# A change to a kernel

A Trainium2 kernel in raw Bass. Each change is traced through the code before it is run; then its result is given, and at the end why.

## The inputs

From the reference program:

~~~python
D_MODEL = 1024
BATCH = 1
SEQ = 1024
DEPTH = 1
CHUNK = 64
MIX_WIDTH = D_MODEL
CONV_WIDTH = MIX_WIDTH // 2
CONV_KERNEL = 31
HGRN_WIDTH = MIX_WIDTH - CONV_WIDTH
HGRN_HEAD_DIM = 128
HGRN_HEADS = HGRN_WIDTH // HGRN_HEAD_DIM
IN_WIDTH = 2 * CONV_WIDTH + 4 * HGRN_WIDTH
D_FF = -(-8 * D_MODEL // (3 * 256)) * 256
N_MOD = 6
EPS = 1e-6
kernel_name = "hymba_conformer_hgrn2_adaln_block"
_drawn_inputs = setup_inputs
def setup_inputs(seed: int = 0) -> dict:
    key = jax.random.key(seed)
    ks = jax.random.split(key, 20)
    nrm = lambda k, shape, s: jax.random.normal(k, shape, jnp.float32) * s
    gain = lambda k, shape: 1.0 + nrm(k, shape, 0.05)
    return {
        "x": nrm(ks[0], (BATCH, SEQ, D_MODEL), 1.0),
        "c": nrm(ks[1], (BATCH, D_MODEL), 1.0),
        "w_ada": nrm(ks[2], (DEPTH, D_MODEL, N_MOD * D_MODEL), D_MODEL ** -0.5),
        "b_ada": nrm(ks[3], (DEPTH, N_MOD * D_MODEL), 0.02),
        "g_pre_mix": gain(ks[4], (DEPTH, D_MODEL)),
        "g_post_mix": gain(ks[5], (DEPTH, D_MODEL)),
        "w_in": nrm(ks[6], (DEPTH, D_MODEL, IN_WIDTH), D_MODEL ** -0.5),
        "conv_w": nrm(ks[7], (DEPTH, CONV_KERNEL, CONV_WIDTH), CONV_KERNEL ** -0.5),
        "conv_b": nrm(ks[8], (DEPTH, CONV_WIDTH), 0.02),
        "conv_ln_g": gain(ks[9], (DEPTH, CONV_WIDTH)),
        "conv_ln_b": nrm(ks[10], (DEPTH, CONV_WIDTH), 0.02),
        "hgrn_lower_bounds": nrm(ks[11], (DEPTH, HGRN_WIDTH), 0.1),
        "hgrn_norm_g": gain(ks[12], (DEPTH, HGRN_HEAD_DIM)),
        "w_out": nrm(ks[13], (DEPTH, MIX_WIDTH, D_MODEL), MIX_WIDTH ** -0.5),
        "g_pre_ffn": gain(ks[14], (DEPTH, D_MODEL)),
        "g_post_ffn": gain(ks[15], (DEPTH, D_MODEL)),
        "w_ffn_in": nrm(ks[16], (DEPTH, D_MODEL, 2 * D_FF), D_MODEL ** -0.5),
        "w_ffn_out": nrm(ks[17], (DEPTH, D_FF, D_MODEL), D_FF ** -0.5),
    }
def setup_inputs(seed=0):
    import zlib
    import numpy as np
    out = dict(_drawn_inputs(seed))
    spreads = {}
    factors = {'conv_b': 6.503, 'conv_ln_g': 2.985, 'conv_ln_b': 8.0, 'hgrn_norm_g': 3.073}
    for name, (base, spread) in spreads.items():
        noise = np.random.default_rng([zlib.crc32(name.encode()), seed]).standard_normal(out[name].shape)
        drawn = base * np.exp(spread * noise) if base else spread * noise
        out[name] = __import__('jax').numpy.asarray(drawn.astype(out[name].dtype))
    for name, factor in factors.items():
        out[name] = (out[name] * factor).astype(out[name].dtype)
    return out
~~~

## The kernel

This version passes the check below. Parts that the changes do not touch are left out, as marked.

~~~python
from contextlib import ExitStack
import concourse.bass as bass
from concourse import mybir
F32 = mybir.dt.float32
F32R = mybir.dt.float32r
BF16 = mybir.dt.bfloat16
I32 = mybir.dt.int32
ALU = mybir.AluOpType
ACT = mybir.ActivationFunctionType
AX_X = mybir.AxisListType.X
ds = bass.ds
P = 128
D = 1024
S = 1024
KT = D // P
TT = S // P
HALF = 512
CHUNK = 64
TAPS = 31
HEADS = 4
# ... lines 21 to 23 left out
D_FF = FFT * P
EPS = 1e-6
LEVELS = [64, 32, 16, 8, 4, 2]
RAW = 2
WS = 3
N_IN = 6 * 4
N_OUT = KT
N_FFN = 3 * FFT
# ... lines 32 to 45 stand in the diff
LN_DVE = 3 * CT
class Tally:
    def __init__(self, eng, sem):
        self.eng, self.sem, self.base, self.turn, self.per, self.n = eng, sem, 0, 0, 0, 0
    def done(self, instruction):
        instruction.then_inc(self.sem, 1)
        self.n += 1
    def wait(self, behind=0):
        self.eng.wait_ge(self.sem, self.base + self.turn * self.per + self.n - behind)
    def last(self):
        return self.sem, self.base + self.turn * self.per + self.n
    def enter(self, turn, per):
        self.base, self.turn, self.per, self.n = self.base + self.n, turn, per, 0
    def leave(self, turns):
        assert self.n == self.per, (self.n, self.per)
        self.base, self.turn, self.per, self.n = self.base + self.per * turns, 0, 0, 0
def build(nc, t_in, out):
# ... lines 63 to 69 left out
    y_spill = nc.dram_tensor("conv_spill", [P, CT, S], F32).ap()
    og_spill = nc.dram_tensor("og_spill", [P, HEADS, S], F32).ap()
    ctx = ExitStack()
    with ctx:
        def sem(name):
            return ctx.enter_context(nc.semaphore(name))
        def group(specs):
            made = []
            with ExitStack() as place:
                for name, shape, dt in specs:
                    made.append(place.enter_context(nc.sbuf_tensor(name, shape, dt)))
# ... lines 81 to 83 left out
        ident = keep("ident", [P, P])
        ones = keep("ones", [P, P])
        masks = keep("masks", [P, len(LEVELS), P])
        scan_keep = keep("scan_keep", [P, S], BF16)
# ... lines 88 to 95 left out
        lb_tmp = keep("lb_tmp", [P, 5, HEADS])
        one_less_lb = keep("one_less_lb", [P, HEADS])
        log_one_less_lb = keep("log_one_less_lb", [P, HEADS])
# ... lines 99 to 107 left out
        xr, dd, ee, qe, kd, kc, kdt, vc = group([
# ... lines 109 to 113 left out
        hb_hi = keep("hb_hi", [P, 4, S], F32R)
        hb_lo = keep("hb_lo", [P, 4, S], F32R)
# ... lines 116 to 123 left out
        _, pmat, state, ogc, mixf, eb, sq, on = group([
# ... lines 125 to 137 left out
        def bank(i):
            return pair[i // 2][:, (i % 2) * HALF:(i % 2 + 1) * HALF]
# ... lines 140 to 165 left out
        u_evac = sem("u_evac")
        ada_loaded = [sem(f"ada_loaded{i}") for i in range(2)]
        ada_used = sem("ada_used")
        modt_summed = sem("modt_summed")
        modt_ready = sem("modt_ready")
        z_log = sem("z_log")
        tap_done = sem("tap_done")
# ... lines 173 to 179 left out
        at_pool_f, at_pool_b = sem("at_pool_f"), sem("at_pool_b")
        at_act_f, at_act_b = sem("at_act_f"), sem("at_act_b")
        at_dve_f, at_dve_b = sem("at_dve_f"), sem("at_dve_b")
        at_pe_f, at_pe_b = sem("at_pe_f"), sem("at_pe_b")
# ... lines 184 to 199 left out
        uhi_ready = sem("uhi_ready")
        u_ready = sem("u_ready")
        down_ready = sem("down_ready")
        y_added = sem("y_added")
        yt_zero = sem("yt_zero")
        out_stored = sem("out_stored")
        def after(order, turn, name):
            return turn * len(order) + (len(order) - order[::-1].index(name))
        lists = {at_pool_f: POOL_F, at_pool_b: POOL_B, at_act_f: ACT_F, at_act_b: ACT_B,
                 at_dve_f: DVE_F, at_dve_b: DVE_B, at_pe_f: PE_F, at_pe_b: PE_B}
        def event(s_, turn, name):
            return s_, after(lists[s_], turn, name) + (CREDIT if s_ is at_pool_b else 0)
        class Signals:
            def __init__(self, s_):
                self.s_, self.given = s_, []
            def __call__(self, name, i_):
                i_.then_inc(self.s_, 1)
                self.given.append(name)
            def close(self):
                assert self.given == lists[self.s_], self.given
        def attention_steps(eng, step):
            step(0, None, 0)
            with eng.Fori(1, TT - 2, 2) as i:
                step(i, i + (-1), 1)
                step(i + 1, i, 0)
            step(TT - 1, TT - 2, 1)
            step(None, TT - 1, 0)
        OUT_K = [4, 5, 6, 7, 0, 1, 2, 3]
        def turn_group(g):
            return g % KT, g // KT
# ... lines 230 to 236 stand in the diff
        def apart(eng, *waits):
            for s_, n in waits:
                eng.wait_ge(s_, n)
            eng.sem_inc(passed, 1)
        block = ctx.enter_context(nc.Block())
        @block.sync
        def _(sp):
            a = lambda t, n: t.rearrange("l (r c) -> (l r) c", c=P)
# ... lines 245 to 253 left out
            def load(g, src, ready):
                if ready is not None:
                    apart(sp, (w_split, ready))
# ... lines 257 to 259 left out
            def in_tile(base, t):
                return w_in_d[:, :, ds(t * P + base * P, P)]
            def in_round(t, first):
                for j, base in enumerate((4, 0, 12, 8, 20, 16)):
                    load(j, in_tile(base, t), None if first and j < RAW else t * 6 + (j - 1))
# ... lines 265 to 270 left out
            sp.wait_ge(og_stored, 16 * HEADS + 16 * CREDIT)
            sp.wait_ge(v_ready, HEADS + CREDIT)
            for par in range(2):
                sp.dma_start(ogc[:, par], og_spill[:, :, par * P:(par + 1) * P]).then_inc(ogc_loaded[par], 16)
            with sp.Fori(2, TT - 1, 2) as c:
                for par in range(2):
                    apart(sp, event(at_dve_b, c + (par - 2), "MIX"))
                    sp.dma_start(ogc[:, par], og_spill[:, :, ds(c * P + par * P, P)]).then_inc(ogc_loaded[par], 16)
            sp.wait_ge(*event(at_pool_b, TT - 1, "LO"))
            sp.wait_ge(y_stored, 16 * CT + 16 * CREDIT)
# ... lines 281 to 288 left out
            def ffn_round(bk, last):
# ... lines 290 to 307 left out
        def _(pool):
            me = Tally(pool, pool_self)
            me.done(pool.memset(ident[:, :], 0.0))
# ... lines 311 to 313 left out
            pool.affine_select(out=ident[:, :], in_=ident[:, :], compare_op=ALU.not_equal, fill=1.0, base=0,
                               pattern=[[-1, P]], channel_multiplier=1).then_inc(consts_ready, 1)
            for n, size in enumerate(LEVELS):
# ... lines 317 to 327 left out
            def split(j, loads, free, to=None):
                apart(pool, (raw_loaded[j % RAW], loads), *([(w_used, free)] if free is not None else []))
                hi, lo = to if to is not None else (w_hi[:, j % WS, :], w_lo[:, j % WS, :])
# ... lines 331 to 333 left out
                pool.tensor_tensor(lo, src, hi, ALU.subtract).then_inc(w_split, 1)
            for j in range(6):
                split(j, 16 * (j // RAW + 1), None if j < WS else j - WS + 1)
            def split_rounds(first, turns):
                r0 = first // 6
# ... lines 339 to 343 left out
            def split_some(first, last):
                for g in range(first, last):
# ... lines 346 to 351 left out
            pool.wait_ge(modt_summed, HEADS)
            me.done(pool.memset(pmat[:, :, :, :], 0.0))
            me.wait()
            pool.memset(state[:, 0, :, :], 0.0).then_inc(at_clear, 1)
            pool.wait_ge(b_ready, HEADS)
            pool.wait_ge(w_used, N_IN)
            def step(i, back, par):
# ... lines 359 to 398 stand in the diff
                split_apart(n)
            G0 = N_IN + N_OUT
            for g in range(G0, G0 + WS):
                split(g % 6, 16 * (g // RAW + 1), G0)
            pool.memset(yt[:, :, :], 0.0).then_inc(yt_zero, 1)
            first = -(-(G0 + WS) // 6) * 6
            split_some(G0 + WS, first)
            split_rounds(first, (N_CHUNKS - first) // 6)
            split_some(N_CHUNKS - N_CHUNKS % 6, N_CHUNKS)
            for i in range(TT - 1):
                pool.wait_ge(tail_read, TT + i + 1)
                pool.tensor_tensor(x1[:, i, :], x1[:, i, :], tail_tmp[:, i % 2, :], ALU.add).then_inc(tail_done, 1)
        @block.scalar
        def _(act):
            me = Tally(act, act_self)
            for s_ in (og_evac, vt_evac, v_ready):
                act.sem_inc(s_, CREDIT)
            for s_ in (og_stored, y_stored):
                act.sem_inc(s_, 16 * CREDIT)
            def root_mean_square(src, junk, col, which, count):
                me.done(act.activation(junk, src, ACT.Square, accum_out=ss[:, which, col:col + 1]))
                me.wait()
                return act.activation(rs[:, which, col:col + 1], ss[:, which, col:col + 1], ACT.Sqrt,
                                      scale=1.0 / count, bias=EPS)
# ... lines 423 to 426 left out
            act.activation(lb_tmp[:, 1, :], lb_tmp[:, 0, :], ACT.Exp).then_inc(cond_ready, 1)
# ... lines 428 to 435 left out
            def hi_parts(call, full, groups):
                for g in groups:
                    kt, half = turn_group(g)
                    act.wait_ge(full_ready, 16 * call + g + 1)
                    dst = (ha_hi if kt < 4 else hb_hi)[:, kt % 4, half * HALF:(half + 1) * HALF]
                    act.activation(dst, full[:, g % 2, :], ACT.Copy).then_inc(hi_ready, 1)
            hi_parts(0, full0, range(16))
            act.wait_ge(h_ready, 16)
            with act.Fori(0, 4) as t:
                me.enter(t, 3)
                def ada_loads(js):
                    for j in js:
                        act.wait_ge(ada_used, t * KT + max(0, j - 1) + CREDIT)
                        act.dma_start(ada[:, j % 2, :], w_ada_d[:, j, ds(t * D + 2 * D, D)]
# ... lines 450 to 452 left out
                act.wait_ge(u_evac, t + CREDIT)
                act.activation(sg[:, :], pair[0][:, :], ACT.Sigmoid).then_inc(gate_sig, 1)
                ada_loads(range(5, KT))
                apart(act, (w_used, t * 6 + 3))
                me.done(act.activation(k[:, t, :], pair[0][:, :], ACT.Sigmoid, scale=-1.0))
                me.done(act.activation(b[:, t, :], pair[0][:, :], ACT.Abs))
                apart(act, me.last())
                me.done(act.activation(b[:, t, :], b[:, t, :], ACT.Exp, scale=-1.0))
                apart(act, me.last())
                act.activation(b[:, t, :], b[:, t, :], ACT.Ln, bias=1.0).then_inc(z_log, 1)
                apart(act, (w_used, t * 6 + 4))
                act.activation(q[:, t, :], pair[1][:, :], ACT.Silu).then_inc(q_evac, 1)
                act.wait_ge(w_used, t * 6 + 5)
                act.wait_ge(og_stored, t * 16 + 16 * CREDIT)
                act.activation(ogt[:, :], pair[0][:, :], ACT.Silu).then_inc(og_evac, 1)
                act.wait_ge(og_evac, t + 1 + CREDIT)
                act.dma_start(og_spill[:, t, :], ogt[:, :]).then_inc(og_stored, 16)
                act.wait_ge(w_used, t * 6 + 6)
                act.activation(vt[:, :], pair[1][:, :], ACT.Copy).then_inc(vt_evac, 1)
                apart(act, (v_turned, t + 1))
                act.activation(v[:, :, ds(t * P, P)], pair[2][:, :].rearrange("s (c n) -> s c n", n=P),
                               ACT.Copy).then_inc(v_ready, 1)
                act.wait_ge(tap_done, t * 2 * TAPS + 2 * TAPS + CREDIT)
                act.dma_start(y_spill[:, t, :], y[:, :]).then_inc(y_stored, 16)
# ... lines 477 to 482 stand in the diff
                    signal = Signals(at_act_f)
                    cols = ds(i * P, P)
                    if not first:
# ... lines 486 to 526 stand in the diff
                if t >= 2:
                    act.wait_ge(ln_pe, 1 + t - 1)
                act.activation(ln_sq[:, t % 2, :], y4[:, t, :], ACT.Square).then_inc(ln_act, 1)
            act.wait_ge(ln_pe, 1 + CT)
            me.done(act.activation(ln_rs[:, :], pair[1][:, :], ACT.Ln, scale=1.0 / (CT * P), bias=EPS))
            me.wait()
            act.activation(ln_rs[:, :], ln_rs[:, :], ACT.Exp, scale=-0.5).then_inc(ln_act, 1)
            for t in range(CT):
                act.wait_ge(ln_dve, CT + t + 1 + max(0, t - 1))
                act.activation(ln_f[:, t % 2, :], y4[:, t, :], ACT.Silu, scale=vec[:, ROW_LNG + t:ROW_LNG + t + 1],
                               bias=vec[:, ROW_LNB + t:ROW_LNB + t + 1]).then_inc(ln_act, 1)
                act.wait_ge(ln_act, CT + 1 + 2 * t + 1)
                act.activation(ha_hi[:, t, :], ln_f[:, t % 2, :], ACT.Copy).then_inc(ln_act, 1)
# ... lines 540 to 552 left out
            def silu_gate(e, used, first=False):
                act.wait_ge(w_used, used)
                if not first:
                    act.wait_ge(ufull_ready, e)
                act.activation(gate[:, :], pair[0][:, :], ACT.Silu).then_inc(gate_silu, 1)
            def u_hi_part(e, slot):
                act.wait_ge(ufull_ready, e + 1)
                act.activation(u_hi[:, slot, :], ufull[:, :], ACT.Copy).then_inc(uhi_ready, 1)
            act.wait_ge(h_ready, 32)
            silu_gate(0, F0 + 1, first=True)
# ... lines 563 to 568 left out
                u_hi_part(bk * 2 + 2, 0)
            silu_gate(FFT - 1, 6 * (FB - 1) + F0 + 3)
            u_hi_part(FFT - 1, 1)
            for i in range(TT):
                act.wait_ge(y_added, (FB - 1) * TT + i + 1 + CREDIT)
                if i >= 2:
                    act.wait_ge(tail_done, TT + i - 1)
                tail_norm(yt[:, i, :], i % 2, i)
        @block.vector
        def _(dve):
            me = Tally(dve, dve_self)
            for s_ in (tap_done, ada_used, modt_ready, y_added, u_evac):
                dve.sem_inc(s_, CREDIT)
            me.done(dve.memset(scan_keep[:, :], 1.0))
            me.wait()
            me.done(dve.memset(scan_keep[:, 0:S:CHUNK], 0.0))
            dve.wait_ge(vec_turned, 1)
            dve.tensor_copy(vec[:, :], pair[3][:, 0:ROWS]).then_inc(vec_ready, 1)
            me.done(dve.tensor_copy(conv_w_col[:, :], pair[3][:, P:P + TAPS * CT]))
            dve.wait_ge(vec_ready, 1)
            lbv = vec[:, ROW_LB:ROW_LB + HEADS]
            dve.tensor_tensor(lb_tmp[:, 0, :], lbv, lbv, ALU.subtract).then_inc(vec_ready, 1)
            dve.wait_ge(cond_ready, 2)
            me.done(dve.reciprocal(lb_tmp[:, 2, :], lb_tmp[:, 1, :]))
            me.wait()
            me.done(dve.tensor_tensor(lb_tmp[:, 3, :], lb_tmp[:, 1, :], lb_tmp[:, 2, :], ALU.mult))
            me.wait()
            me.done(dve.tensor_tensor(lb_tmp[:, 2, :], lb_tmp[:, 3, :], lb_tmp[:, 3, :], ALU.subtract))
            me.wait()
            dve.tensor_scalar(one_less_lb[:, :], lb_tmp[:, 2, :], -1.0, 1.0, ALU.mult, ALU.add).then_inc(vec_ready, 1)
            def normalise(dst, src, col, which):
                me.done(dve.reciprocal(rs[:, which, col:col + 1], rs[:, which, col:col + 1]))
                me.wait()
                return dve.tensor_scalar(dst, src, rs[:, which, col:col + 1], None, ALU.mult)
            for kt in range(KT):
                dve.wait_ge(ada0_loaded[kt % 3], 16 * (kt // 3 + 1))
                if kt == 0:
                    dve.wait_ge(cond_ready, 1)
                    i_ = dve.tensor_scalar(acc0[:, :], ada0[:, 0, :], cond[:, 0:1], None, ALU.mult)
                else:
                    dve.wait_ge(ada0_used, kt)
                    i_ = dve.scalar_tensor_tensor(out=acc0[:, :], in0=ada0[:, kt % 3, :], scalar=cond[:, kt:kt + 1],
                                                  in1=acc0[:, :], op0=ALU.mult, op1=ALU.add)
# ... lines 612 to 615 left out
            me.done(dve.tensor_tensor(mod[:, 0:16], pair[3][:, 256:272], vec[:, ROW_BADA:ROW_BADA + 16], ALU.add))
            me.wait()
            dve.scalar_tensor_tensor(out=gs[:, 0, :], in0=mod[:, 8:16], scalar=1.0,
                                     in1=vec[:, ROW_GPRE1:ROW_GPRE1 + KT], op0=ALU.add, op1=ALU.mult).then_inc(mod_ready, 1)
            dve.wait_ge(mod_ready, 1)
            def modulate(call, full, shift, groups):
                def lo(g):
                    kt, half = turn_group(g)
                    dve.wait_ge(hi_ready, 16 * call + g + 1)
                    cols = slice(half * HALF, (half + 1) * HALF)
                    hi = (ha_hi if kt < 4 else hb_hi)[:, kt % 4, cols]
                    dve.tensor_tensor((ha_lo if kt < 4 else hb_lo)[:, kt % 4, cols], full[:, g % 2, :], hi,
                                      ALU.subtract).then_inc(h_ready, 1)
                for g in groups:
# ... lines 630 to 633 left out
                    dve.tensor_scalar(full[:, g % 2, :], bank(4 * call + g % 4), gs[:, call, kt:kt + 1],
                                      mod[:, shift + kt:shift + kt + 1], ALU.mult, ALU.add).then_inc(full_ready, 1)
# ... lines 636 to 643 left out
            with dve.Fori(0, 4) as t:
                me.enter(t, IN_DVE)
                dve.wait_ge(tap_done, t * 2 * TAPS + CREDIT)
# ... lines 647 to 651 left out
                for j in range(KT):
# ... lines 653 to 655 left out
                    else:
                        dve.wait_ge(ada_used, t * KT + j + CREDIT)
                        i_ = dve.scalar_tensor_tensor(out=acc[:, :], in0=ada[:, j % 2, :], scalar=cond[:, j:j + 1],
                                                      in1=acc[:, :], op0=ALU.mult, op1=ALU.add)
                    i_.then_inc(ada_used, 1)
# ... lines 661 to 663 left out
                dve.tensor_tensor(u[:, TAPS - 1:], sg[:, :], pair[1][:, :], ALU.mult).then_inc(u_evac, 1)
                dve.wait_ge(u_evac, t + 1 + CREDIT)
                dve.wait_ge(y_stored, t * 16 + 16 * CREDIT)
                def taps(lo, hi):
                    for j in range(lo, hi):
                        for h in range(2):
# ... lines 670 to 673 left out
                            else:
                                dve.wait_ge(tap_done, t * 2 * TAPS + (2 * j + h - 1) + CREDIT)
                                i_ = dve.scalar_tensor_tensor(out=dst, in0=src, scalar=tile_w[:, j:j + 1], in1=dst,
                                                              op0=ALU.mult, op1=ALU.add)
                            i_.then_inc(tap_done, 1)
                taps(0, 11)
                dve.wait_ge(z_log, t + 1)
                dve.scalar_tensor_tensor(out=b[:, t, :], in0=pair[0][:, :], scalar=0.0, in1=b[:, t, :],
                                         op0=ALU.min, op1=ALU.subtract).then_inc(z_evac, 1)
                dve.wait_ge(z_evac, t + 1)
                me.done(dve.tensor_scalar(b[:, t, :], b[:, t, :], lb_tmp[:, 0, 0:1], None, ALU.add))
                me.done(dve.tensor_scalar(k[:, t, :], k[:, t, :], tile_cols[:, 1:2], None, ALU.mult))
                me.wait()
                dve.tensor_tensor_scan(b[:, t, :], scan_keep[:, :], b[:, t, :], 0.0, ALU.mult, ALU.add).then_inc(b_ready, 1)
                taps(11, TAPS)
                dve.wait_ge(modt_summed, t + 1)
                dve.tensor_tensor(mod[:, ds(t * KT + 16, KT)], pair[3][:, 288:288 + KT],
                                  vec[:, ds(t * KT + (ROW_BADA + 16), KT)], ALU.add).then_inc(modt_ready, 1)
            me.leave(4)
            dve.wait_ge(modt_ready, 4 + CREDIT)
            dve.scalar_tensor_tensor(out=gs[:, 1, :], in0=mod[:, 32:40], scalar=1.0,
                                     in1=vec[:, ROW_GPRE2:ROW_GPRE2 + KT], op0=ALU.add, op1=ALU.mult).then_inc(mod_ready, 1)
            dve.tensor_tensor(gg[:, 0, :], mod[:, 16:24], vec[:, ROW_GPOST1:ROW_GPOST1 + KT], ALU.mult).then_inc(mod_ready, 1)
            dve.tensor_tensor(gg[:, 1, :], mod[:, 40:48], vec[:, ROW_GPOST2:ROW_GPOST2 + KT], ALU.mult).then_inc(mod_ready, 1)
            me.wait()
            dve.wait_ge(w_used, N_IN)
            dve.wait_ge(v_ready, HEADS + CREDIT)
            dve.wait_ge(b_ready, HEADS)
            dve.wait_ge(consts_ready, 3)
            dve.wait_ge(at_clear, 1)
            def step(i, back, par):
                def on_front(s_, name):
                    dve.wait_ge(*event(s_, i, name))
                if i is not None:
                    signal = Signals(at_dve_f)
                    cols = ds(i * P, P)
                if back is not None:
                    signal_b = Signals(at_dve_b)
                def scaled(n):
                    if i is None:
                        return
                    on_front(at_act_f, f"E{n}")
                    ev, xv, kv, qv = (w.rearrange("p h (g s c) -> p h g s c", s=2, c=LEVELS[n] // 2)
                                      for w in (ee[:, n % 3], xr[:, n % 3], k[:, :, cols], q[:, :, cols]))
                    signal(f"XL{n}", dve.tensor_tensor(xv[:, :, :, 0, :], kv[:, :, :, 0, :], ev[:, :, :, 0, :], ALU.mult))
                    signal(f"X{n}", dve.tensor_tensor(xv[:, :, :, 1, :], qv[:, :, :, 1, :], ev[:, :, :, 1, :], ALU.mult))
                def place(n):
                    if i is None:
                        return
                    waits = [event(at_pe_f, i, f"S{n}" if n >= 0 else "DIAG")]
                    if n >= 0:
                        waits.append(event(at_dve_f, i, f"P{n - 1}" if n else "PD"))
                    apart(dve, *waits)
                    mask = masks[:, n, :] if n >= 0 else ident[:, :]
# ... lines 728 to 775 stand in the diff
            dve.tensor_copy(ggb[:, :], pair[3][:, :]).then_inc(ggb_ready, 1)
            dve.wait_ge(ln_pe, 1)
            for t in range(CT):
                dve.scalar_tensor_tensor(out=y4[:, t, :], in0=pair[0][:, :], scalar=-1.0 / (CT * P), in1=y4[:, t, :],
                                         op0=ALU.mult, op1=ALU.add).then_inc(ln_dve, 1)
            dve.wait_ge(ln_act, CT + 1)
            def ln_lo(t):
                dve.wait_ge(ln_act, CT + 1 + 2 * (t + 1))
                dve.tensor_tensor(ha_lo[:, t, :], ln_f[:, t % 2, :], ha_hi[:, t, :], ALU.subtract).then_inc(ln_dve, 1)
            for t in range(CT):
                dve.tensor_tensor(y4[:, t, :], y4[:, t, :], ln_rs[:, :], ALU.mult).then_inc(ln_dve, 1)
# ... lines 787 to 789 left out
            def scaled_product(i, src, slot, count):
# ... lines 791 to 793 left out
                dve.scalar_tensor_tensor(out=tail_tmp[:, slot, :], in0=src, scalar=rs[:, 1, i:i + 1], in1=ggb[:, :],
                                         op0=ALU.mult, op1=ALU.mult).then_inc(tail_read, 1)
            def residual(i):
                scaled_product(i, out_pair(i)[:, :], 1, i + 1)
                dve.wait_ge(tail_read, i + 1)
                dve.tensor_tensor(x1[:, i, :], x1[:, i, :], tail_tmp[:, 1, :], ALU.add).then_inc(tail_done, 1)
# ... lines 800 to 813 left out
            def u_full(e, used, first=False):
                dve.wait_ge(gate_silu, e + 1)
                dve.wait_ge(w_used, used)
                if not first:
                    dve.wait_ge(u_ready, e)
                dve.tensor_tensor(ufull[:, :], gate[:, :], pair[1][:, :], ALU.mult).then_inc(ufull_ready, 1)
            def u_low(e, slot):
                dve.wait_ge(uhi_ready, e + 1)
                dve.tensor_tensor(u_lo[:, slot, :], ufull[:, :], u_hi[:, slot, :], ALU.subtract).then_inc(u_ready, 1)
            def add_tile(bk, i, used):
# ... lines 824 to 827 left out
                dve.tensor_tensor(yt[:, i, :], yt[:, i, :], pair[2 + i % 2][:, :], ALU.add).then_inc(y_added, 1)
# ... lines 829 to 855 left out
        def _(pe):
# ... lines 857 to 859 left out
            pe.transpose(pair[3][:, P:P + TAPS * CT], rows_b[:, :], ident[0:TAPS * CT, 0:TAPS * CT]).then_inc(vec_turned, 1)
# ... lines 861 to 867 left out
            def turn_tiles(call, src, groups):
                for g in groups:
# ... lines 870 to 872 left out
                    for i in range(4):
                        tile = 4 * half + i
                        pe.wait_ge(xs_ready, TT * call + tile + 1)
                        i_ = pe.transpose(bank(4 * call + g % 4)[:, i * P:(i + 1) * P],
                                          src[:, tile % src.shape[1], kt * P:(kt + 1) * P], ident[:, :])
                    i_.then_inc(turned, 1)
            turn_tiles(0, x0, range(16))
            def split_product(dst, slot, w_cols, x_hi, x_lo, first, last):
                wh, wl = w_hi[:, slot, w_cols], w_lo[:, slot, w_cols]
                steps = [(wh, x_hi), (wh, x_lo), (wl, x_hi)]
                for s_, (w, x) in enumerate(steps):
                    for half in range(2):
                        cols = slice(half * HALF, (half + 1) * HALF)
                        i_ = pe.matmul(dst[:, cols], w, x[:, cols], start=first and s_ == 0, stop=last and s_ == 2)
                return i_
            def project(dst, slot):
                for kt in range(KT):
                    hi, lo = (ha_hi, ha_lo) if kt < 4 else (hb_hi, hb_lo)
                    i_ = split_product(dst, slot, slice(kt * P, (kt + 1) * P), hi[:, kt % 4, :], lo[:, kt % 4, :],
# ... lines 892 to 894 left out
            with pe.Fori(0, 4) as t:
                free = [(og_evac, t + CREDIT), (vt_evac, t + CREDIT), (gate_sig, t + 1), (u_evac, t + 1 + CREDIT), (z_evac, t + 1), (q_evac, t + 1)]
                for j in range(6):
# ... lines 898 to 900 left out
                    if j == 2:
                        pe.wait_ge(ada_used, t * KT + KT + CREDIT)
                        pe.wait_ge(modt_ready, t + CREDIT)
                        column_sums(acc, pair[3][:, 288:288 + KT], KT).then_inc(modt_summed, 1)
                pe.wait_ge(vt_evac, t + 1 + CREDIT)
                pe.wait_ge(v_ready, t + CREDIT)
                for c in range(TT):
                    i_ = pe.transpose(pair[2][:, c * P:(c + 1) * P], vt[:, c * P:(c + 1) * P], ident[:, :])
                i_.then_inc(v_turned, 1)
            pe.wait_ge(modt_ready, 4 + CREDIT)
            pe.wait_ge(v_ready, 4 + CREDIT)
# ... lines 912 to 919 stand in the diff
                    for h in range(HEADS):
                        o = bank(5)[:, h * P:(h + 1) * P]
                        pe.matmul(o, pmat[:, bp, h, :], vc[:, bp, h, :], start=True, stop=False, skip_group_check=True)
                        for j in range(2):
                            rows = slice(j * CHUNK, (j + 1) * CHUNK)
# ... lines 925 to 966 stand in the diff
            def gg_rows(call, dst):
                for n in range(KT):
                    i_ = pe.matmul(dst[:, n * P:(n + 1) * P], gg[:, call, n:n + 1].to_broadcast([P, P]), ident[:, :],
                                   start=True, stop=True)
                i_.then_inc(ggb_pe, 1)
            pe.wait_ge(mod_ready, 4)
            pe.wait_ge(*event(at_pool_b, TT - 1, "LO"))
            gg_rows(0, pair[3])
            def token_product(dst, x_hi, x_lo, wh, wl, first, last):
                for s_, (x, w) in enumerate([(x_hi, wh), (x_hi, wl), (x_lo, wh)]):
                    for half in range(2):
                        cols = slice(half * HALF, (half + 1) * HALF)
                        i_ = pe.matmul(dst[:, cols], x, w[:, cols], start=first and s_ == 0, stop=last and s_ == 2)
                return i_
            def out_tile(i, steps):
                tokens = slice(i * P, (i + 1) * P)
                for n in steps:
# ... lines 984 to 986 left out
                    hi, lo = (ha_hi, ha_lo) if kt < 4 else (hb_hi, hb_lo)
# ... lines 988 to 994 left out
            for t in range(CT):
                for half in range(2):
                    cols = slice(half * HALF, (half + 1) * HALF)
                    i_ = pe.matmul(pair[0][:, cols], ones[:, :], y4[:, t, cols], start=t == 0, stop=t == CT - 1)
            i_.then_inc(ln_pe, 1)
            out_tile(0, range(4))
            for t in range(CT):
                pe.wait_ge(ln_act, t + 1)
                for half in range(2):
                    cols = slice(half * HALF, (half + 1) * HALF)
                    i_ = pe.matmul(pair[1][:, cols], ones[:, :], ln_sq[:, t % 2, cols], start=t == 0, stop=t == CT - 1)
# ... lines 1006 to 1027 left out
            def down(bk, need, slot):
                pe.wait_ge(w_split, need + 2)
                pe.wait_ge(u_ready, bk * 2 + 2)
                for i in range(TT):
                    pe.wait_ge(y_added, bk * TT + max(0, i - 1) + CREDIT)
# ... lines 1033 to 1069 left out
~~~

## The check

Each version is built for the chip and then run in the instruction-level simulator with its race detector on. The run must end, and the outputs must be finite and agree with the reference within bounds. A version can fail by a data race, a semaphore race, a deadlock, NaN or inf, wrong values, a read of memory that it has not written, or a refusal by the build. The simulator fills memory that was never written with NaN and refuses most reads of bytes that still belong to an earlier tile.

## Change 1, to the kernel above

~~~diff
--- before.py
+++ after.py
@@ -32,14 +32,14 @@
 N_CHUNKS = N_IN + N_OUT + N_FFN
 ROW_C, ROW_GPRE1, ROW_GPOST1, ROW_GPRE2, ROW_GPOST2 = 0, 8, 16, 24, 32
 ROW_BADA, ROW_CB, ROW_LNG, ROW_LNB, ROW_LB, ROW_NG, ROWS = 40, 88, 92, 96, 100, 104, 105
-POOL_F = ["DKD", "D0", "KD", "QE", "D1", "D2", "D3", "D4", "D5"]
+POOL_F = ["D0", "D1", "DKD", "KD", "QE", "D2", "D3", "D4", "D5"]
 POOL_B = ["LO"]
-ACT_F = ["KC", "VC", "EKD", "EB", "EL0", "E0", "EL1", "E1", "KDT", "EL2", "E2", "EL3", "E3", "EL4", "E4", "EL5", "E5"]
+ACT_F = ["KC", "VC", "EL0", "E0", "EL1", "E1", "EKD", "EB", "EL2", "E2", "KDT", "EL3", "E3", "EL4", "E4", "EL5", "E5"]
 ACT_B = ["SQ", "LN", "RSTD", "HI"]
-DVE_F = ["XL0", "X0", "XL1", "X1", "PD", "P0", "XL2", "X2", "P1", "XL3", "X3", "P2", "XL4", "X4", "P3",
-         "XL5", "X5", "P4"] + ["ST1"] * 4 + ["ST0"] * 4 + ["P5"]
+DVE_F = ["XL0", "X0", "XL1", "X1", "PD", "XL2", "X2", "P0", "P1", "XL3", "X3", "P2", "XL4", "X4",
+         "P3", "XL5", "X5"] + ["ST1"] * 4 + ["P4"] + ["ST0"] * 4 + ["P5"]
 DVE_B = ["SS", "ON", "MIX"]
-PE_F = ["KDT", "DIAG", "S0", "S1", "S2", "C0", "C1", "S3", "S4", "S5"]
+PE_F = ["DIAG", "S0", "S1", "KDT", "S2", "C0", "C1", "S3", "S4", "S5"]
 PE_B = ["O", "OT"]
 VEC_LOADS = 12
 CREDIT = 1
@@ -230,7 +230,7 @@
         def out_pair(i):
             return pair[i + 2 if i < 2 else i % 2]
         def score_bank(n):
-            return bank((0, 1, 7)[(n + 1) % 3])
+            return bank((0, 1, 6, 7)[(n + 1) % 4])
         def ogc_count(turn, par):
             return 8 * (turn + (2 - par))
         passed = sem("passed")
@@ -359,40 +359,48 @@
                 if i is not None:
                     signal = Signals(at_pool_f)
                     cols = ds(i * P, P)
-                    if isinstance(i, int) and i == 0:
-                        pass
-                    else:
-                        apart(pool, event(at_act_f, i - 1, "E5"))
+                    first = isinstance(i, int) and i == 0
                     bch = b[:, :, cols].rearrange("p h (g c) -> p h g c", c=CHUNK)
-                    signal("DKD", pool.tensor_tensor(dd[:, 2].rearrange("p h (g c) -> p h g c", c=CHUNK), bch,
-                                                     bch[:, :, :, CHUNK - 1:CHUNK].to_broadcast([P, HEADS, 2, CHUNK]),
-                                                     ALU.subtract))
                     def diff(n):
+                        if n >= 3:
+                            apart(pool, event(at_act_f, i, f"E{n - 3}"))
+                        elif n < 2 and not first:
+                            apart(pool, event(at_act_f, i - 1, f"E{n + 3}"))
                         size = LEVELS[n]
                         bv = b[:, :, cols].rearrange("p h (g c) -> p h g c", c=size)
                         ref = bv[:, :, :, size // 2 - 1:size // 2].to_broadcast([P, HEADS, P // size, size])
                         signal(f"D{n}", pool.tensor_tensor(dd[:, n % 3].rearrange("p h (g c) -> p h g c", c=size),
                                                            bv, ref, ALU.subtract))
                     diff(0)
+                    diff(1)
+                    if not first:
+                        apart(pool, event(at_act_f, i - 1, "E5"))
+                    signal("DKD", pool.tensor_tensor(dd[:, 2].rearrange("p h (g c) -> p h g c", c=CHUNK), bch,
+                                                     bch[:, :, :, CHUNK - 1:CHUNK].to_broadcast([P, HEADS, 2, CHUNK]),
+                                                     ALU.subtract))
                     apart(pool, event(at_act_f, i, "EKD"))
-                    if not (isinstance(i, int) and i == 0):
+                    if not first:
                         apart(pool, event(at_pe_f, i - 1, "KDT"))
                     signal("KD", pool.tensor_tensor(kd[:, :, :], k[:, :, cols], ee[:, 2], ALU.mult))
                     apart(pool, event(at_act_f, i, "EB"))
                     signal("QE", pool.tensor_tensor(qe[:, par], q[:, :, cols], eb[:, :, :], ALU.mult))
-                    for n in range(1, 6):
-                        if n >= 3:
-                            apart(pool, event(at_act_f, i, f"E{n - 3}"))
+                    for n in range(2, 5):
                         diff(n)
+                if back is not None and i is not None:
+                    low(back)
+                if i is not None:
+                    diff(5)
                     signal.close()
                 else:
                     pool.wait_ge(*event(at_dve_f, back, "P5"))
                     split_apart(WS)
-                if back is not None:
-                    signal = Signals(at_pool_b)
-                    cols = ds(back * P, P)
-                    apart(pool, event(at_act_b, back, "HI"))
-                    signal("LO", pool.tensor_tensor(hb_lo[:, :, cols], mixf[:, :, :], hb_hi[:, :, cols], ALU.subtract))
+                    low(back)
+            def low(back):
+                signal = Signals(at_pool_b)
+                apart(pool, event(at_act_b, back, "HI"))
+                signal("LO", pool.tensor_tensor(hb_lo[:, :, ds(back * P, P)], mixf[:, :, :],
+                                                hb_hi[:, :, ds(back * P, P)], ALU.subtract))
+                signal.close()
             pool.sem_inc(at_pool_b, CREDIT)
             attention_steps(pool, step)
             for n in range(WS + 1, N_OUT):
@@ -477,6 +485,7 @@
             me.leave(4)
             act.wait_ge(b_ready, HEADS)
             act.wait_ge(v_ready, HEADS + CREDIT)
+            act.preload_act_table_set("natural_log_exp_and_others")
             def step(i, back, par):
                 if i is not None:
                     first = isinstance(i, int) and i == 0
@@ -486,41 +495,49 @@
                         apart(act, event(at_pe_f, i - 1, "DIAG"))
                     signal("KC", act.activation(kc[:, :, :], k[:, :, cols], ACT.Copy))
                     signal("VC", act.activation(vc[:, par], v[:, i, :].rearrange("s (h n) -> s h n", n=P), ACT.Copy))
-                    act.wait_ge(*event(at_pool_f, i, "DKD"))
-                    if not first:
-                        act.wait_ge(*event(at_dve_f, i - 1, "ST0"))
-                    signal("EKD", act.activation(ee[:, 2], dd[:, 2], ACT.Exp, scale=-1.0))
-                    signal("EB", act.activation(eb[:, :, :], b[:, :, cols], ACT.Exp))
                     def decay(n):
                         act.wait_ge(*event(at_pool_f, i, f"D{n}"))
                         if n >= 3:
                             act.wait_ge(*event(at_dve_f, i, f"X{n - 3}"))
+                        elif n < 2 and not first:
+                            act.wait_ge(*event(at_dve_f, i - 1, f"X{n + 3}"))
                         dv, ev = (w[:, n % 3].rearrange("p h (g s c) -> p (h g) s c", s=2, c=LEVELS[n] // 2)
                                   for w in (dd, ee))
                         signal(f"EL{n}", act.activation(ev[:, :, 0, :], dv[:, :, 0, :], ACT.Exp, scale=-1.0))
                         signal(f"E{n}", act.activation(ev[:, :, 1, :], dv[:, :, 1, :], ACT.Exp))
                     decay(0)
+                    decay(1)
                 if back is not None:
                     signal_b = Signals(at_act_b)
                     act.wait_ge(*event(at_pe_b, back, "O"))
                     signal_b("SQ", act.activation(sq[:, :, :], bank(5).rearrange("s (h n) -> s h n", n=P), ACT.Square))
                 if i is not None:
-                    decay(1)
-                    act.wait_ge(*event(at_pe_f, i, "KDT"))
-                    signal("KDT", act.activation(kdt[:, :, :], bank(2).rearrange("s (h n) -> s h n", n=P), ACT.Copy))
+                    act.wait_ge(*event(at_pool_f, i, "DKD"))
+                    if not first:
+                        act.wait_ge(*event(at_dve_f, i - 1, "X5"))
+                    signal("EKD", act.activation(ee[:, 2], dd[:, 2], ACT.Exp, scale=-1.0))
+                    if not first:
+                        apart(act, event(at_dve_f, i - 1, "ST0"), event(at_pool_f, i - 1, "QE"))
+                    signal("EB", act.activation(eb[:, :, :], b[:, :, cols], ACT.Exp))
                 if back is not None:
                     act.wait_ge(*event(at_dve_b, back, "SS"))
                     signal_b("LN", act.activation(rs[:, 2, 0:4], ss[:, 2, 0:4], ACT.Ln, scale=1.0 / P, bias=EPS))
                     act.wait_ge(*event(at_act_b, back, "LN"))
                     signal_b("RSTD", act.activation(rs[:, 2, 4:8], rs[:, 2, 0:4], ACT.Exp, scale=-0.5))
                 if i is not None:
-                    for n in range(2, 6):
+                    act.wait_ge(*event(at_pool_f, i, "KD"))
+                    decay(2)
+                    act.wait_ge(*event(at_pe_f, i, "KDT"))
+                    signal("KDT", act.activation(kdt[:, :, :], bank(2).rearrange("s (h n) -> s h n", n=P), ACT.Copy))
+                    for n in range(3, 5):
                         decay(n)
-                    signal.close()
                 if back is not None:
                     apart(act, event(at_dve_b, back, "MIX"))
                     signal_b("HI", act.activation(hb_hi[:, :, ds(back * P, P)], mixf[:, :, :], ACT.Copy))
                     signal_b.close()
+                if i is not None:
+                    decay(5)
+                    signal.close()
             attention_steps(act, step)
             for t in range(CT):
                 act.wait_ge(ln_dve, t + 1)
@@ -728,48 +745,52 @@
                     signal(f"P{n}" if n >= 0 else "PD",
                            dve.copy_predicated(pmat[:, par], mask.bitcast(I32).unsqueeze(1).to_broadcast([P, HEADS, P]),
                                                score_bank(n).rearrange("s (h n) -> s h n", n=P)))
+                def next_state(j):
+                    if i is None:
+                        return
+                    on_front(at_pe_f, f"C{j}")
+                    if j:
+                        on_front(at_dve_f, "ST1")
+                    elif not (isinstance(i, int) and i == 0):
+                        dve.wait_ge(*event(at_dve_f, i - 1, "ST0"))
+                    last = CHUNK * (j + 1) - 1
+                    for h in range(HEADS):
+                        signal("ST0" if j else "ST1", dve.scalar_tensor_tensor(
+                            out=state[:, (2 * par + j + 1) % 4, h, :], in0=state[:, 2 * par + j, h, :],
+                            scalar=eb[:, h, last:last + 1], in1=bank(3 + j)[:, h * P:(h + 1) * P],
+                            op0=ALU.mult, op1=ALU.add))
                 scaled(0)
+                scaled(1)
+                place(-1)
+                scaled(2)
+                place(0)
                 if back is not None:
                     dve.wait_ge(*event(at_act_b, back, "SQ"))
                     signal_b("SS", dve.tensor_reduce(ss[:, 2, 0:4], sq[:, :, :], AX_X, ALU.add))
-                scaled(1)
-                place(-1)
-                place(0)
+                place(1)
+                scaled(3)
                 if back is not None:
                     dve.wait_ge(*event(at_act_b, back, "RSTD"))
                     signal_b("ON", dve.tensor_tensor(on[:, :, :], bank(5).rearrange("s (h n) -> s h n", n=P),
                                                      rs[:, 2, 4:8].unsqueeze(2).to_broadcast([P, HEADS, P]), ALU.mult))
-                scaled(2)
-                place(1)
-                scaled(3)
                 place(2)
+                scaled(4)
                 if back is not None:
                     dve.wait_ge(*event(at_pe_b, back, "OT"))
                     dve.wait_ge(ogc_loaded[1 - par], ogc_count(back, 1 - par))
                     if not (isinstance(back, int) and back == 0):
                         dve.wait_ge(*event(at_pool_b, back - 1, "LO"))
                     signal_b("MIX", dve.scalar_tensor_tensor(
-                        out=mixf[:, :, :], in0=bank(6).rearrange("p (h n) -> p h n", n=P),
+                        out=mixf[:, :, :], in0=bank(2).rearrange("p (h n) -> p h n", n=P),
                         scalar=vec[:, ROW_NG:ROW_NG + 1], in1=ogc[:, 1 - par], op0=ALU.mult, op1=ALU.mult))
                     signal_b.close()
-                scaled(4)
                 place(3)
                 scaled(5)
+                next_state(0)
                 place(4)
+                next_state(1)
+                place(5)
                 if i is not None:
-                    for j in range(2):
-                        on_front(at_pe_f, f"C{j}")
-                        if j:
-                            on_front(at_dve_f, "ST1")
-                        elif not (isinstance(i, int) and i == 0):
-                            dve.wait_ge(*event(at_dve_f, i - 1, "ST0"))
-                        last = CHUNK * (j + 1) - 1
-                        for h in range(HEADS):
-                            signal("ST0" if j else "ST1", dve.scalar_tensor_tensor(
-                                out=state[:, (2 * par + j + 1) % 4, h, :], in0=state[:, 2 * par + j, h, :],
-                                scalar=eb[:, h, last:last + 1], in1=bank(3 + j)[:, h * P:(h + 1) * P],
-                                op0=ALU.mult, op1=ALU.add))
-                    place(5)
                     signal.close()
             attention_steps(dve, step)
             dve.wait_ge(ggb_pe, 1)
@@ -912,8 +933,31 @@
             def step(i, back, par):
                 def on_front(s_, name):
                     pe.wait_ge(*event(s_, i, name))
+                first = isinstance(i, int) and i == 0
+                signal = Signals(at_pe_f)
+                signal_b = Signals(at_pe_b)
+                def scores(n):
+                    if i is None:
+                        return
+                    on_front(at_dve_f, f"X{n}")
+                    if n >= 3:
+                        on_front(at_dve_f, "PD" if n == 3 else f"P{n - 4}")
+                    elif n < 2 and not first:
+                        pe.wait_ge(*event(at_dve_f, i - 1, f"P{n + 4}"))
+                    for h in range(HEADS):
+                        i_ = pe.matmul(score_bank(n)[:, h * P:(h + 1) * P], xr[:, n % 3, h, :], xr[:, n % 3, h, :],
+                                       start=True, stop=True)
+                    signal(f"S{n}", i_)
+                if i is not None:
+                    on_front(at_act_f, "KC")
+                    if not first:
+                        pe.wait_ge(*event(at_dve_f, i - 1, "P3"))
+                    for h in range(HEADS):
+                        i_ = pe.matmul(score_bank(-1)[:, h * P:(h + 1) * P], kc[:, h, :], q[:, h, ds(i * P, P)],
+                                       start=True, stop=True)
+                    signal("DIAG", i_)
+                scores(0)
                 if back is not None:
-                    signal_b = Signals(at_pe_b)
                     bp = 1 - par
                     pe.wait_ge(*event(at_pool_f, back, "QE"))
                     pe.wait_ge(*event(at_dve_f, back, "P5"))
@@ -925,42 +969,33 @@
                             i_ = pe.matmul(o[rows, :], qe[:, bp, h, rows], state[:, 2 * bp + j, h, :], start=False,
                                            stop=True, skip_group_check=True)
                     signal_b("O", i_)
+                scores(1)
                 if i is not None:
-                    signal = Signals(at_pe_f)
                     on_front(at_pool_f, "KD")
+                    if back is not None and not (isinstance(back, int) and back == 0):
+                        pe.wait_ge(*event(at_dve_b, back - 1, "MIX"))
                     for h in range(HEADS):
                         i_ = pe.transpose(bank(2)[:, h * P:(h + 1) * P], kd[:, h, :], ident[:, :])
                     signal("KDT", i_)
-                    on_front(at_act_f, "KC")
-                    for h in range(HEADS):
-                        i_ = pe.matmul(score_bank(-1)[:, h * P:(h + 1) * P], kc[:, h, :], q[:, h, ds(i * P, P)],
-                                       start=True, stop=True)
-                    signal("DIAG", i_)
-                    for n in range(len(LEVELS)):
-                        on_front(at_dve_f, f"X{n}")
-                        if n >= 2:
-                            on_front(at_dve_f, "PD" if n == 2 else f"P{n - 3}")
+                scores(2)
+                if i is not None:
+                    on_front(at_act_f, "KDT")
+                    for j in range(2):
+                        rows = slice(j * CHUNK, (j + 1) * CHUNK)
                         for h in range(HEADS):
-                            i_ = pe.matmul(score_bank(n)[:, h * P:(h + 1) * P], xr[:, n % 3, h, :], xr[:, n % 3, h, :],
+                            i_ = pe.matmul(bank(3 + j)[:, h * P:(h + 1) * P], kdt[rows, h, :], vc[rows, par, h, :],
                                            start=True, stop=True)
-                        signal(f"S{n}", i_)
-                        if n == 1 and back is not None:
-                            turn_output(back, signal_b)
-                        if n == 2:
-                            on_front(at_act_f, "KDT")
-                            for j in range(2):
-                                rows = slice(j * CHUNK, (j + 1) * CHUNK)
-                                for h in range(HEADS):
-                                    i_ = pe.matmul(bank(3 + j)[:, h * P:(h + 1) * P], kdt[rows, h, :], vc[rows, par, h, :],
-                                                   start=True, stop=True)
-                                signal(f"C{j}", i_)
+                        signal(f"C{j}", i_)
+                if back is not None:
+                    turn_output(back, signal_b)
+                for n in range(3, 6):
+                    scores(n)
+                if i is not None:
                     signal.close()
-                elif back is not None:
-                    turn_output(back, signal_b)
             def turn_output(back, signal_b):
                 pe.wait_ge(*event(at_dve_b, back, "ON"))
                 for h in range(HEADS):
-                    i_ = pe.transpose(bank(6)[:, h * P:(h + 1) * P], on[:, h, :], ident[:, :])
+                    i_ = pe.transpose(bank(2)[:, h * P:(h + 1) * P], on[:, h, :], ident[:, :])
                 signal_b("OT", i_)
                 signal_b.close()
             attention_steps(pe, step)
~~~

### Trace

1. Hunks, in order.
 - Order lists `POOL_F`, `ACT_F`, `DVE_F`, `PE_F`: these set the counts on which every `event` on `at_pool_f`, `at_act_f`, `at_dve_f` or `at_pe_f` waits.
 - `score_bank`: four banks 0, 1, 6, 7 in place of three (0, 1, 7).
 - Pool `step`: `D0` and `D1` go before `DKD`; `D5` goes after `LO`; `LO` moves into `low`. Touches `dd`, `kd`, `qe`, `hb_lo`.
 - Scalar: a table preload; `decay(0)` and `decay(1)` go first, then `SQ`, `EKD`, `EB`, `LN`, `RSTD`, `decay(2)`, `KDT`, `decay(3)`, `decay(4)`, `HI`, `decay(5)`. Touches `ee`, `eb`, `kdt`, `rs`, `hb_hi`.
 - Vector: `scaled`, `place`, `next_state` and the back chain `SS`, `ON`, `MIX` are re-interleaved; `MIX` now reads bank 2.
 - Tensor: `scores(n)`, with `DIAG` first, `O` after `S0`, `KDT` after `S1`, `OT` into bank 2 after `C1`.

2. Do the lists match the code? `Signals.close` asserts `self.given == lists[self.s_]`.
 - Pool gives D0, D1, DKD, KD, QE, D2, D3, D4, D5, equal to `POOL_F`.
 - Scalar gives KC, VC, EL0, E0, EL1, E1, EKD, EB, EL2, E2, KDT, then levels 3 to 5: 17 names, equal to `ACT_F`.
 - Vector gives XL0, X0, XL1, X1, PD, XL2, X2, P0, P1, XL3, X3, P2, XL4, X4, P3, XL5, X5, four ST1, P4, four ST0, P5, equal.
 - Tensor gives DIAG, S0, S1, KDT, S2, C0, C1, S3, S4, S5, equal.
 No assertion fires. `low` is defined after `step` but before `attention_steps` calls it, so the name exists.

3. Score banks. n = -1, 0, 1, 2, 3, 4, 5 map to 0, 1, 6, 7, 0, 1, 6. Is a bank overwritten before its copy into `pmat`? S3 waits PD, S4 waits P0, S5 waits P1. In the next turn DIAG (bank 0) waits P3, S0 (bank 1) waits P4, S1 (bank 6) waits P5. S2 (bank 7) follows the previous P2, which precedes the P3 that DIAG waited for. In turn 0 bank 6 last held the modulation sums, and `pe.wait_ge(modt_ready, 4 + CREDIT)` orders their read. These banks are covered.

4. Bank 2 is now shared by `KDT` and `OT`. KDT(i) waits `MIX` of back - 1, the last reader of the previous OT. OT(back) comes after `on_front(at_act_f, "KDT")`, which shows that the `kdt` copy has left the bank. Covered as well.

5. Slot 2 of `dd` and `ee`. DKD writes `dd[:, 2]` after E5 of i - 1, EKD reads it, and Pool waits `EKD` before D2 overwrites it. EKD writes `ee[:, 2]` after X5 of i - 1; KD reads it; the scalar queue waits `event(at_pool_f, i, "KD")` before `decay(2)`. `eb` is rewritten after ST0 and QE of i - 1. Each has its closing wait.

6. Turn 0, `step(0, None, 0)`. With `back` None, LN, RSTD, SQ and HI are skipped. Scalar runs decay(0), decay(1), EKD (DKD comes from Pool with no wait on turn 0), EB, then decay(2) once KD is done. Pool's KD needs only EKD. Vector runs X0, X1, PD, then X2 once E2 arrives, then P0. `xr` slots: X3 follows P1, and P0 had already waited for S0, so slot 0 is free. PE waits KD before KDT; scalar copies KDT; C0 and C1 follow. Turn 0 completes.

7. Turn 1, `step(i, i + (-1), 1)` with i = 1, back = 0. Question: does the back chain on the scalar queue fit the vector order? Scalar, in order, after `decay(1)`:
 - `act.wait_ge(*event(at_pe_b, back, "O"))`, then SQ;
 - EKD and EB;
 - `act.wait_ge(*event(at_dve_b, back, "SS"))`, then LN, RSTD;
 - only then the KD wait and `decay(2)`, which signals EL2 and E2.
 Vector, in order: `scaled(0)`, `scaled(1)`, `place(-1)`, `scaled(2)`, `place(0)`, and only then the `SQ` wait and `signal_b("SS", ...)`. `scaled(2)` begins with `on_front(at_act_f, f"E{n}")`, that is E2 of turn 1.

8. The numbers. E2 is the tenth of 17 names, so `event(at_act_f, 1, "E2")` is 17 + 10 = 27. Before LN the scalar queue has given KC, VC, EL0, E0, EL1, E1, EKD, EB of turn 1: 17 + 8 = 25. `event(at_dve_b, 0, "SS")` is 0 * 3 + 1 = 1, and `at_dve_b` is 0, since turn 0 had no back half. `event` adds a `CREDIT` only for `at_pool_b`. Scalar stops for SS at 1; vector stops for `at_act_f` at 27. SS stands behind `scaled(2)`, and E2 stands behind LN.

9. Can anything break the cycle? Each engine runs its own instruction stream in program order, and a wait in it holds what follows; the Trainium skill gives the scalar and vector queues as strict FIFO. In the printed code E2 comes only from the scalar `decay(2)`, and SS only from this vector `tensor_reduce`. In the removed order SS came directly after `scaled(0)`, which needs only E0, so the cycle is new.

10. Do the engines reach that point? O(0) on PE needs QE and P5 of turn 0, which step 6 delivers, and S0 of turn 1, which needs X0. SQ then runs. DKD needs E5 of turn 0, EKD needs X5 of turn 0, EB needs ST0 and QE of turn 0: all given. PD needs DIAG of turn 1, which needs KC of turn 1 and P3 of turn 0. Vector therefore arrives at `scaled(2)` and scalar at LN on every schedule.

11. Remaining places. `preload_act_table_set("natural_log_exp_and_others")` names a set that the Trainium skill lists as holding both exp and ln; nothing printed shows the builder's handling of the call. Pool's `low(back)` waits HI, which needs MIX: that lies further along the same stalled chain, and Pool itself stops earlier, at D3 or D4 or at `low`. The operand kinds are unchanged: vector reads one PSUM input in MIX, and Pool touches only SBUF.

12. Weighing. Banks and buffers are ordered by printed lines, and the signal lists agree. The fault is the circular wait in turn 1: LN waits SS, SS follows `scaled(2)`, `scaled(2)` waits E2, E2 follows LN. It does not depend on timing and comes before any output. The forecast is a deadlock; the small remainder covers an earlier race report or a refusal of the table preload.

Verdict before the run: it deadlocks (chance of passing: 3 in 100).

### Result

The version deadlocked.

~~~text
DeadlockException: Deadlock detected!
simulate(): machine quiescent with 23 timeline(s) still parked — deadlock:
  Core 0: ACT waits for DVE, DVE waits for ACT.
  The program has branches, so an instruction said to be still to come may never run.
  Core 0: ACT is stuck at I-1270 (Activation, kernel.py:524): at_dve_b (Sem150) is 0 and must be >= 1. DVE I-2390 (TensorReduce, kernel.py:769) would add 1, but comes 8 instructions after I-2365, where DVE is stuck; 11 more instructions would add to it.
  Core 0: DVE is stuck at I-2365 (TensorTensor, kernel.py:735): at_act_f (Sem147) is 25 and must be >= 27. ACT I-1212 (Activation, kernel.py:496) adds 1 on each pass of its loop, and ACT is stuck in that loop at I-1270; 50 more instructions would add to it.
  Core 0: PL is stuck at I-608 (EventSemaphore, just before kernel.py:40
~~~

## Trying a fix

Steps 7 to 9 found it: ACT at LN needs `at_dve_b` 1, while DVE at XL2 needs `at_act_f` 27 and has 25. SS must precede `scaled(2)`. Separately, KDT's wait for `MIX` of `back - 1` computes 0 in turn 1; `LO` carries `CREDIT`.

~~~diff
--- before.py
+++ after.py
@@ -763,9 +763,9 @@
                 scaled(1)
                 place(-1)
-                scaled(2)
-                place(0)
                 if back is not None:
                     dve.wait_ge(*event(at_act_b, back, "SQ"))
                     signal_b("SS", dve.tensor_reduce(ss[:, 2, 0:4], sq[:, :, :], AX_X, ALU.add))
+                scaled(2)
+                place(0)
                 place(1)
                 scaled(3)
@@ -974,5 +974,5 @@
                     on_front(at_pool_f, "KD")
                     if back is not None and not (isinstance(back, int) and back == 0):
-                        pe.wait_ge(*event(at_dve_b, back - 1, "MIX"))
+                        pe.wait_ge(*event(at_pool_b, back - 1, "LO"))
                     for h in range(HEADS):
                         i_ = pe.transpose(bank(2)[:, h * P:(h + 1) * P], kd[:, h, :], ident[:, :])
~~~

SQ needs O, which needs only X0 of this turn, so SS now completes without E2 and LN opens the way to `decay(2)`. The forward lists keep their order. `LO` of `back - 1` follows HI and MIX, so bank 2 stays guarded, and its first count is 1. Later waits, traced through OT, MIX, HI and D5, form no cycle. A race hidden by the early stop remains the main risk. Chance of passing: 85 in 100.

The patched version passed the check.

The run confirms the cure on the simulator; no chip ran the patched version. The PE hunk was not tested alone, and KDT's count 0 was never shown to fail. That hunk has no part in the cure: KDT already waits for `KD` of its own turn, which Pool issues after its wait for HI of `back - 1` and after LO of `back - 1`, and that HI follows MIX.

SS loses its place behind X2 and P0. "SS must precede `scaled(2)`" is too strong: `decay(2)` could instead go before LN's SS wait. "needs only X0 of this turn" omits `decay(1)` ahead of SQ.

## Why change 1 failed

The deciding rule is that of the in-order streams in step 9, and the message bears it out: a wait in an engine's stream holds everything behind it, so a signal placed after a wait cannot help to meet that wait. Turn 0 escapes because `back` is None. The original kernel was protected by its vector order, in which SS followed `scaled(0)`.

A chip would hang too: the cycle is in the programmed semaphore waits, and the Trainium skill's page on hangs names an unsatisfiable set of waits as a cause.

The trace in hindsight. Steps 7 and 8 decided it, and step 9 correctly places the last sound order in the removed vector code.

Step 11 says that Pool stops "at D3 or D4 or at `low`"; the first two choices are false and the third is right. D3 waits E0 and D4 waits E1, the fourth and sixth names of turn 1, at 21 and 23, both met at 25. Pool therefore gets as far as the `HI` wait in `low`.

Step 4 passes over turn 1, where the count for `MIX` of `back - 1` is 0, so that wait holds nothing; no earlier OT exists there, and bank 2 is not at risk.

Step 11 left the builder's handling of the table preload open; the program was built and reached turn 1, which settles that the build accepts it, and the patched version passed with the preload in it.

To carry over. When two engines' streams are re-interleaved around signals that pass both ways, list for each wait the signals queued behind it, and check that giving the awaited one needs none of them, whether directly or through another engine; use the first turn in which both halves run.
